# A change to a kernel

A Trainium2 kernel in raw Bass. Each change is traced through the code before it is run; then its result is given, and at the end why.

## The inputs

From the reference program:

~~~python
D_MODEL = 1024
BATCH = 1
SEQ = 1024
DEPTH = 1
DEC_BATCH = 8
DEC_SEQ = 4
PAST_LEN = 4096
PAGE_SIZE = 128
A_HEADS = 8
A_KV_HEADS = 2
A_HEAD_DIM = 64
IDX_HEADS = 4
IDX_DIM = 64
TOPK_MAX = 256
B_HEADS = 4
B_HEAD_DIM = 64
MEM_TOKENS = 256
MEM_HEADS = 4
MEM_HEAD_DIM = 128
D_FF = 2816
CONV_W = 3
NUM_BUCKETS = 32
MAX_DISTANCE = 128
Q_BLOCK = 128
EPS = 1e-6
A_Q = A_HEADS * A_HEAD_DIM
A_KV = A_KV_HEADS * A_HEAD_DIM
IDX_Q = IDX_HEADS * IDX_DIM
B_QK = B_HEADS * 2 * B_HEAD_DIM
B_V = B_HEADS * 2 * B_HEAD_DIM
GROUP_WIDTHS = (A_Q, A_KV, A_KV, IDX_Q, IDX_DIM, IDX_HEADS, B_QK, B_QK, B_V)
D_IN = sum(GROUP_WIDTHS)
MIX_WIDTH = A_Q + B_V
N_BIAS_HEADS = A_HEADS + B_HEADS
MEM_W = MEM_HEADS * MEM_HEAD_DIM
kernel_name = 'hybrid_dsa_diffattn_decoder_step'
~~~

The reference program's inputs, by name, type and shape:

~~~text
x_prompt: float32 [1, 1024, 1024]
x_sample: float32 [8, 4, 1024]
mem_prompt: float32 [1, 256, 1024]
cache_a_k: float32 [1, 320, 128, 2, 64]
cache_a_v: float32 [1, 320, 128, 2, 64]
cache_idx_k: float32 [1, 320, 128, 64]
cache_b_k: float32 [1, 320, 128, 4, 2, 64]
cache_b_v: float32 [1, 320, 128, 4, 128]
cache_mem_k: float32 [1, 8, 256, 4, 128]
cache_mem_v: float32 [1, 8, 256, 4, 128]
state_ffn_conv: float32 [1, 8, 2, 2816]
page_table: int32 [8, 32]
rel_bias: float32 [32, 12]
norm_mix: float32 [1, 1024]
w_in: float32 [1, 1024, 2628]
a_q_norm: float32 [1, 64]
a_k_norm: float32 [1, 64]
b_q_norm: float32 [1, 64]
b_k_norm: float32 [1, 64]
diff_lambda: float32 [1, 4, 64]
diff_subln: float32 [1, 128]
w_out: float32 [1, 1024, 1024]
norm_mem_x: float32 [1, 1024]
norm_mem_src: float32 [1, 1024]
w_mem_q: float32 [1, 1024, 512]
w_mem_kv: float32 [1, 1024, 1024]
mem_q_norm: float32 [1, 128]
mem_k_norm: float32 [1, 128]
w_mem_o: float32 [1, 512, 1024]
norm_ffn: float32 [1, 1024]
w_up: float32 [1, 1024, 2816]
w_gate: float32 [1, 1024, 2816]
ffn_conv_w: float32 [1, 3, 2816]
ffn_conv_b: float32 [1, 2816]
w_down: float32 [1, 2816, 1024]
~~~

## The kernel

This version passes the check below. Parts that the changes do not touch are left out, as marked.

~~~python
import math
from contextlib import ExitStack
import numpy as np
import concourse.bass as bass
from concourse import mybir
F32 = mybir.dt.float32
BF16 = mybir.dt.bfloat16
I32 = mybir.dt.int32
ACT = mybir.ActivationFunctionType
ALU = mybir.AluOpType
AX = mybir.AxisListType
P = 128
D = 1024
KC = D // P
SEQ = 1024
NB = SEQ // P
DEC_B, DEC_T = 8, 4
NS = DEC_B * DEC_T
NT = NB + 1
# ... lines 20 to 22 left out
TOPK = 256
A_H, A_KV, B_H, HD, IDX_H = 8, 2, 4, 64, 4
MEM, MEM_H, MEM_D = 256, 4, 128
# ... lines 26 to 101 left out
        self.eng, self.sem, self.n = eng, sem, 0
# ... lines 103 to 111 left out
class Stage:
    def __init__(self, nc, ctx, name):
        self.nc, self.ctx, self.name = nc, ctx, name
    def sb(self, n, shape, dt=F32):
        return self.ctx.enter_context(self.nc.sbuf_tensor(f"{self.name}_{n}", shape, dt))
# ... lines 117 to 126 left out
            for s in Stage.ended:
                pool.sem_clear(s)
    Stage.ended.clear()
COL = {}
_n = 0
for _name, _k in (("norm_mix", KC), ("norm_mem_x", KC), ("norm_mem_src", KC), ("norm_ffn", KC),
                  ("a_q", 1), ("b_q", 1), ("mem_q", 1), ("conv_b", FT), ("conv_w", 3 * FT)):
# ... lines 134 to 143 stand in the diff
    HEADS = 12
    SAMPLE = HEADS + 1
    def __init__(self, nc, ctx, io, M, K):
        self.nc, self.io, self.M, self.K = nc, io, M, K
        S = Stage(nc, ctx, "setup")
        self.rows = S.sb("rows", [NCOL, P])
        work, score = M.top.work[:].rearrange("p a n -> p (a n)"), M.top.score
# ... lines 151 to 158 left out
        M.const_setup = place(io["consts"].shape[1] - M.const.shape[1])
# ... lines 160 to 165 left out
        self.first, self.loaded = S.sem("first"), S.sem("loaded")
# ... lines 167 to 171 left out
    def first_loads(self, sp):
        M, io = self.M, self.io
        def load(dst, src):
            sp.dma_start(dst, src).then_inc(self.first, 16)
            self.n_first += 16
        def rowload(name, src, k):
            load(self.rows[COL[name]:COL[name] + k, :], src.rearrange("(k p) -> k p", p=P))
        load(M.ident[:], io["ident"][:])
        rowload("norm_mix", io["norm_mix"][0], KC)
        rowload("norm_mem_x", io["norm_mem_x"][0], KC)
        rowload("norm_mem_src", io["norm_mem_src"][0], KC)
        rowload("norm_ffn", io["norm_ffn"][0], KC)
        for e in range(2):
            load(self.rows[COL["a_q"]:COL["a_q"] + 1, 64 * e:64 * e + 64], io["a_q_norm"][:])
            load(self.rows[COL["b_q"]:COL["b_q"] + 1, 64 * e:64 * e + 64], io["b_q_norm"][:])
        load(self.rows[COL["mem_q"]:COL["mem_q"] + 1, :], io["mem_q_norm"][:])
        rowload("conv_b", io["ffn_conv_b"][0], FT)
        load(self.rows[COL["conv_w"]:COL["conv_w"] + 3 * FT, :], io["ffn_conv_w"][0].rearrange("w (k p) -> (w k) p", p=P))
    def other_loads(self, sp):
        M, io = self.M, self.io
# ... lines 192 to 205 left out
    def turn_columns(self, pe):
        pe.wait_ge(self.first, self.n_first)
        self.nc.tensor.transpose(self.M.PS[:, 4, 0:NCOL], self.rows[:], self.K("ident")[0:NCOL, 0:NCOL]
                                 ).then_inc(self.cols_tr, 1)
    def columns(self, dve):
        nc, M = self.nc, self.M
# ... lines 212 to 219 left out
        for n in ("a_q", "b_q"):
            link(nc.vector.tensor_scalar(M.cols[:, COL[n]:COL[n] + 1], M.cols[:, COL[n]:COL[n] + 1],
# ... lines 222 to 232 left out
        nc, M, K = self.nc, self.M, self.K
# ... lines 234 to 249 left out
    def act(self, eng, s):
        nc, M = self.nc, self.M
        h = s - 1
        if 0 <= h < self.HEADS:
# ... lines 254 to 256 left out
            nc.scalar.copy(self.toe[:, h % 4, :], M.PS[:, 3, 0:3 * P]).then_inc(self.bias_cp, 1)
# ... lines 258 to 260 left out
    def dve(self, eng, s, room):
        nc, M, K = self.nc, self.M, self.K
# ... lines 263 to 271 left out
        if s == 0:
# ... lines 273 to 275 left out
            nc.vector.tensor_reduce(self.lam2, self.lamw, axis=AX.X, op=ALU.add).then_inc(self.lam_ready, 1)
# ... lines 277 to 292 left out
        if s == 4:
            eng.wait_ge(self.lam_exp, 1)
            link(nc.vector.tensor_tensor(self.lam, self.lam2e[:, 0:1], self.lam2e[:, 1:2], ALU.subtract))
            link(nc.vector.tensor_scalar(M.neg_lam[:], self.lam, LAM0, -1.0, ALU.add, ALU.mult))
            link(nc.vector.tensor_scalar(M.branch_coef[:], K("branch")[:, 1:2], M.neg_lam[:], None, ALU.mult))
            link(nc.vector.tensor_tensor(M.branch_coef[:], M.branch_coef[:], K("branch")[:, 0:1], ALU.add))
            link(nc.vector.tensor_scalar(M.gain_sub[:], M.gain_sub[:], 1.0 - LAM0, None, ALU.mult))
        if 2 <= s < 5:
# ... lines 301 to 304 left out
            for i in range(1, rk):
                link(nc.vector.scalar_tensor_tensor(ix, pages[:, :, i], K(f"page_{n}")[:, i:i + 1], ix,
                                                    ALU.mult, ALU.add))
            link(nc.vector.tensor_scalar(ix, ix, float(PAGE // rk), K(f"sub_{n}"), ALU.mult, ALU.add))
            link(nc.vector.tensor_copy(table[:], ix))
        if s == self.SAMPLE + 1:
            eng.wait_ge(self.samp_mm, 1)
            for k in range(2):
                o = k * (P + NS)
                link(nc.vector.tensor_copy(M.bias_s[:, k, :], M.PS[:, 3, o:o + P]))
                for g in range(2):
                    link(nc.vector.tensor_tensor(M.bias_new[:, k, g, :], M.PS[:, 3, o + P:o + P + NS],
                                                 K(f"new_mask{g}"), ALU.add))
def norm_transpose_stage(nc, M, K, name, X, tiles, out, col, wait_x=None, begin=None, io=None):
    with ExitStack() as ctx:
# ... lines 320 to 327 left out
        with nc.Block() as block:
# ... lines 329 to 346 left out
            def _(pool):
                if begin:
                    pool.wait_ge(begin.chain, 1)
                for t in tiles:
                    n = rows_of(t)
                    pool.wait_ge(sq_done, t + 1)
                    nc.gpsimd.tensor_scalar(ms[0:n, t:t + 1], ss[0:n, t:t + 1], 1.0 / D, EPS,
                                            ALU.mult, ALU.add).then_inc(ms_done, 1)
# ... lines 355 to 358 left out
            def _(dve):
                def evacuate(t):
                    n = rows_of(t)
                    dve.wait_ge(tr_done, t + 1)
                    for b in range(2):
                        last = nc.vector.tensor_tensor(
                            out[:, 4 * b:4 * b + 4, t * P:t * P + n],
                            M.PS[:, 2 * (t % 2) + b, 0:4 * n].rearrange("p (c n) -> p c n", c=4),
                            M.cols[:, col + 4 * b:col + 4 * b + 4].unsqueeze(2).to_broadcast([P, 4, n]), ALU.mult)
                    last.then_inc(evac_done, 1)
# ... lines 369 to 393 left out
def projection_stage(nc, M, K, name, XT, kc, tiles, w_dram, chunks, w=None, sq=None, beside=None):
    steps = [(j, t) for j in range(len(chunks)) for t in tiles]
# ... lines 396 to 398 left out
    normed = lambda s: count(s, lambda c: c.norm is not None)
# ... lines 400 to 403 left out
    with ExitStack() as ctx:
# ... lines 405 to 410 left out
        M.nat, M.kd = nat, kd
# ... lines 412 to 419 left out
        mm_done, act_done, ss_done, ms_done, rstd_done, nat_done, nat_mul, tr_done, evac_done = (
            S.sem(n) for n in ("mm_done", "act_done", "ss_done", "ms_done", "rstd_done", "nat_done",
                               "nat_mul", "tr_done", "evac_done"))
        sides = beside(S, evac_done) if beside else []
        def wait_nat(eng, s):
            c = chunks[steps[s][0]]
            if c.norm:
                eng.wait_ge(nat_mul, normed(s + 1))
            if c.gains:
                eng.wait_ge(nat_done, count(s + 1, lambda c: c.gains is not None))
        with nc.Block() as block:
            @block.sync
            def _(sp):
                def load(j):
                    if j >= 2:
                        sp.wait_ge(mm_done, (j - 1) * T)
                    c = chunks[j]
                    if j == 0:
                        for x, first in enumerate(w_first):
                            sp.dma_start(w[:, 0, 2 * x:2 * x + 2, 0:c.width],
                                         w_dram[2 * x * P:(2 * x + 2) * P, c.off:c.off + c.width]
                                         .rearrange("(k p) n -> p k n", p=P)).then_inc(first, 16)
# ... lines 442 to 461 left out
            def _(pe):
# ... lines 463 to 477 left out
                for s, (j, t) in enumerate(steps):
# ... lines 479 to 481 left out
                    if s >= 3:
                        pe.wait_ge(act_done, s - 2)
                        if normed(s - 2):
                            pe.wait_ge(nat_mul, normed(s - 2))
# ... lines 486 to 491 left out
                    last.then_inc(mm_done, 1)
# ... lines 493 to 499 left out
            def _(act):
                def evacuate(s):
                    j, t = steps[s]
                    c = chunks[j]
                    if c.sources is None:
                        return
                    k = turned(s)
                    act.wait_ge(tr_done, k + 1)
                    for dst, src, gain in c.targets(t, rows_of(t), M.PS[:, 4 + k % 2, :]):
                        if gain is None:
                            last = nc.scalar.copy(dst, src)
                        else:
                            last = nc.scalar.activation(dst, src, ACT.Copy, scale=gain)
                    last.then_inc(evac_done, 1)
                for s, (j, t) in enumerate(steps):
                    c, n = chunks[j], rows_of(t)
                    act.wait_ge(mm_done, s + 1)
                    ps = M.PS[0:n, s % 3, :]
                    last = None
                    if c.norm:
                        if s >= 2 and normed(s - 1):
                            act.wait_ge(ss_done, normed(s - 1))
# ... lines 522 to 537 left out
            def _(pool):
                k = 0
                for s, (j, t) in enumerate(steps):
# ... lines 541 to 546 left out
                    nc.gpsimd.tensor_scalar(ms[0:n, s % 2, 0:h], ss[0:n, s % 2, 0:h], 1.0 / c.norm[1], EPS,
                                            ALU.mult, ALU.add).then_inc(ms_done, 1)
# ... lines 549 to 552 left out
            def _(dve):
                def sums(s, k):
# ... lines 555 to 558 left out
                    nc.vector.tensor_reduce(ss[0:n, s % 2, 0:cols // hd],
                                            sq[0:n, s % 2, 0:cols].rearrange("p (h d) -> p h d", d=hd),
                                            axis=AX.X, op=ALU.add).then_inc(ss_done, 1)
# ... lines 562 to 604 left out
class BlockScores:
    def __init__(self, nc, M, K, S, evac_done, step0):
        self.nc, self.M, self.K = nc, M, K
# ... lines 608 to 620 left out
        nc, M = self.nc, self.M
# ... lines 622 to 631 left out
    def act(self, eng, s):
        if not self.piece(s):
            return
        nc, M = self.nc, self.M
        n, i, k, a, b = self.piece(s)
        eng.wait_ge(self.i_done, n + 1)
        for y in range(2):
            if n:
                eng.wait_ge(self.used, 2 * n - 1 + y)
            nc.scalar.activation(self.relu[:, y, 0:b - a], M.PS[:, 6 + y, 0:b - a], ACT.Relu,
                                 scale=HD ** -0.5 * IDX_H ** -0.5).then_inc(self.relu_done, 1)
# ... lines 643 to 645 left out
        nc, M = self.nc, self.M
# ... lines 647 to 670 left out
        self.first = TOPK // P
# ... lines 672 to 675 left out
        self.steps = self.search()
# ... lines 677 to 843 left out
        last = nc.tensor.matmul(out[:, a:b], K("ident"), bias[:, a + o:b + o], start=False, stop=True,
                                skip_group_check=True)
    return last
def prompt_differential_stage(nc, io, M, K):
# ... lines 848 to 864 left out
    with ExitStack() as ctx:
# ... lines 866 to 885 left out
        with nc.Block() as block:
# ... lines 887 to 943 left out
            def _(act):
# ... lines 945 to 955 left out
                for what, n in order:
                    for x, blocks in enumerate(groups(what, n)):
# ... lines 958 to 967 left out
                        nc.scalar.copy(dst, src).then_inc(pt_ready, 1)
# ... lines 969 to 980 left out
            def _(pool):
                for n in range(N):
                    x = slice(n % 2, n % 2 + 1)
                    pool.wait_ge(o_sq, n + 1)
                    nc.gpsimd.tensor_scalar(oms[:, x], oss[:, x], 1.0 / (2 * HD), eps[:, x], ALU.mult,
                                            ALU.add).then_inc(o_ms, 1)
# ... lines 987 to 991 left out
            def _(dve):
# ... lines 993 to 1009 left out
                for n, (i, h) in enumerate(heads):
# ... lines 1011 to 1020 left out
                    nc.vector.scalar_tensor_tensor(comb[:, n % 2, 0:nk], p1, r, p0, ALU.mult,
                                                   ALU.add).then_inc(comb_done, 1)
# ... lines 1023 to 1030 left out
    steps, n = [], 0
# ... lines 1032 to 1036 left out
def prompt_selective(nc, M, K, S):
    steps = selective_steps()
    first, mask_at = TOPK // P, M.top.at
# ... lines 1040 to 1092 left out
    def turned(eng, copy, n, i, e):
        for x in range(1 if i < 4 else 2):
            k0, k1 = 4 * x, min(4 * x + 4, i + 1)
            eng.wait_ge(t_done[e], turned_before(n) + x + 1)
            copy(pt[:, e, k0:k1, :], slot(e, k0 * P, k1 * P).rearrange("p (k q) -> p k q", q=P)).then_inc(pt_done[e], 1)
    def act(eng):
        for step in steps:
# ... lines 1100 to 1109 left out
            elif step[0] == "V":
                _, n, i, p = step
                eng.wait_ge(v_done, n + 1)
                nc.scalar.copy(M.QTA[:, p, i * P:(i + 1) * P], M.PS[:, 0, 0:P]).then_inc(out_done, 1)
# ... lines 1114 to 1176 left out
class Walk:
# ... lines 1178 to 1182 left out
        self.steps = []
# ... lines 1184 to 1204 left out
    def first(self, n):
# ... lines 1206 to 1217 left out
        return sum(not self.first(m) for m in range(n))
# ... lines 1219 to 1224 left out
def sample_attention(nc, io, M, K, S):
    walk = Walk()
    chunks, steps, fill = walk.chunks, walk.steps, walk.fill
# ... lines 1228 to 1255 left out
    cut = S.sb("cut", [P, 2])
# ... lines 1257 to 1266 left out
    def pool(eng):
# ... lines 1268 to 1304 left out
        nc.gpsimd.tensor_scalar(oms[:], oss[:], 1.0 / (2 * HD), EPS, ALU.mult, ALU.add).then_inc(o_ms, 1)
# ... lines 1306 to 1314 left out
    def pe(eng):
# ... lines 1316 to 1320 left out
        def index(n_i, h, g, a4):
            for j in range(4):
                eng.wait_ge(loaded[0][4 * g + j], 16 * (h + 1))
                t = bank(("i", h, g, a4, j))
                for q in range(4):
                    a = 4 * a4 + q
                    last = nc.tensor.transpose(t[:, q * P:(q + 1) * P], kv[:, 4 * g + j, a * P:(a + 1) * P], K("ident"))
                last.then_inc(t_full, 1)
            eng.wait_ge(t_read, fill["i", h, g, a4, 3] + 1)
            if n_i:
                eng.wait_ge(relu_done, n_i)
            else:
                eng.wait_ge(w_ready, 1)
            if h and g == 0 and a4 == 0:
                eng.wait_ge(sc_done, h)
            for e in range(2):
                s = slice(64 * e, 64 * e + 64)
                for j in range(4):
                    last = nc.tensor.matmul(M.PS[32 * j:32 * j + 32, L0 + e, :], M.QBI[s, 4 * g + j, :],
                                            kt[s, j, 0:CH], start=True, stop=True)
            last.then_inc(i_done, 1)
# ... lines 1342 to 1444 left out
        def outputs(n):
# ... lines 1446 to 1450 left out
            if n and walk.first(n):
                eng.wait_ge(mixed, walk.news.index(n - 1) + 1)
# ... lines 1453 to 1492 left out
    def act(eng):
        def turned(key, dst):
            x = fill[key]
            eng.wait_ge(t_full, x + 1)
            nc.scalar.copy(dst, M.PS[0:dst.shape[0], T0 + x % 2, 0:dst.shape[1]]).then_inc(t_read, 1)
        def relu(dst, src, n_i):
            eng.wait_ge(i_done, n_i + 1)
            nc.scalar.activation(dst, src, ACT.Relu, scale=HD ** -0.5 * IDX_H ** -0.5).then_inc(relu_done, 1)
# ... lines 1501 to 1510 left out
        for step in steps:
# ... lines 1512 to 1518 left out
            elif step[0] == "I":
# ... lines 1520 to 1522 left out
                nc.scalar.copy(score[s, 0:SEGW], M.PS[s, L0:L1 + 1, :].rearrange("p b n -> p (b n)")).then_inc(sc_done, 1)
# ... lines 1524 to 1538 left out
    def dve(eng):
        link = Chain(eng, chain)
        def cuts():
# ... lines 1542 to 1559 left out
            nc.vector.tensor_reduce(cut_t[:, :, 1], work[0:NS, 0:SEGS * TOPK].rearrange("p (s n) -> p s n", s=SEGS),
                                    axis=AX.X, op=ALU.add).then_inc(cut_ready, 1)
# ... lines 1562 to 1586 left out
        for step in steps:
            if step[0] == "I" and step[1] == NCI - 1:
                eng.wait_ge(sc_mm, NCI + 1)
                eng.wait_ge(sc_done, NCI)
                nc.vector.tensor_tensor(score[96:128, SEGW:SEGW + NS], M.PS[96:128, L1, 0:NS], K("idx_mask")[96:128],
                                        ALU.add).then_inc(sc_done, 1)
# ... lines 1593 to 1595 left out
            elif step[0] == "s":
# ... lines 1597 to 1602 left out
                if walk.first(n):
                    nc.vector.tensor_reduce(nmax[:, x], M.PS[:, L0, 0:w], axis=AX.X, op=ALU.max,
                                            negate=True).then_inc(st_done, 1)
                else:
                    link(nc.vector.tensor_reduce(cmax[:], M.PS[:, L0, 0:w], axis=AX.X, op=ALU.max, negate=True))
# ... lines 1608 to 1611 left out
            elif step[0] == "o":
# ... lines 1613 to 1617 left out
                if walk.first(n):
# ... lines 1619 to 1621 left out
                else:
                    eng.wait_ge(a_ready, walk.rescaled(n) + 1)
                    link(nc.vector.scalar_tensor_tensor(tot[:], tot[:], alpha[:, x], csum[:, x], ALU.mult, ALU.add))
                    eng.wait_ge(pv_done, n + 1)
                    nc.vector.scalar_tensor_tensor(oacc[:, 0:kw], oacc[:, 0:kw], alpha[:, x], M.PS[:, L1, 0:kw],
                                                   ALU.mult, ALU.add).then_inc(o_done, 1)
# ... lines 1628 to 1644 left out
            elif step[0] == "f":
                n = step[1]
                f = walk.news.index(n)
# ... lines 1648 to 1652 left out
                else:
                    nc.vector.tensor_tensor(part, M.PS[0:NS, L1, :], part, ALU.add).then_inc(mixed, 1)
# ... lines 1655 to 1658 left out
        nc.vector.tensor_reduce(oss[:], osq[:].rearrange("p (h d) -> p h d", h=4), axis=AX.X, op=ALU.add).then_inc(o_ss, 1)
# ... lines 1660 to 1682 left out
def residual_stage(nc, M, K, name, lhs, kc, w_dram, ncol, store=None, spare=None):
    tiles = [0, 1, NB] + list(range(2, NB))
    steps = [(q, t) for q in range(D // ncol) for t in tiles]
    with ExitStack() as ctx:
        S = Stage(nc, ctx, name)
        w = (S.sb("w", [P, kc, ncol]), spare)
        fold = S.sb("fold", [P, NS])
        quarter = S.sb("quarter", [P, 2, ncol])
        w_loaded = [S.sem(f"w_loaded{i}") for i in range(2)]
        first_at = [kc * x // 4 for x in range(5)]
        w_first = [S.sem(f"w_first{i}") for i in range(4)]
        mm_done, added, stored = S.sem("mm_done"), S.sem("added"), S.store_sem("stored")
        q_mm, q_read, fold_ready = S.sem("q_mm"), S.sem("q_read"), S.sem("fold_ready")
        with nc.Block() as block:
            @block.sync
            def _(sp):
                def load(q):
                    if q >= 2:
                        sp.wait_ge(mm_done, (q - 1) * NT)
# ... lines 1702 to 1705 left out
                    for x, first in enumerate(w_first):
                        c0, c1 = first_at[x:x + 2]
                        sp.dma_start(w[0][:, c0:c1], rows[:, c0:c1]).then_inc(first, 16)
                load(0)
                n = 0
                for s, (q, t) in enumerate(steps):
                    if t == 0 and q + 1 < D // ncol:
                        load(q + 1)
                    if store is not None:
                        sp.wait_ge(added, s + 1)
# ... lines 1716 to 1720 left out
            def _(pe):
                def quarters(q):
                    if q >= 2:
                        pe.wait_ge(q_read, q - 1)
                    for c in range(kc):
                        j = c % 4
                        last = nc.tensor.matmul(M.PS[32 * j:32 * j + 32, 4 + q % 2, 0:ncol], lhs(c, NB),
                                                w[q % 2][:, c, :], start=(c < 4), stop=(c + 4 >= kc))
                    last.then_inc(q_mm, 1)
                for s, (q, t) in enumerate(steps):
                    if t == 0 and q:
                        pe.wait_ge(w_loaded[q % 2], 16 * ((q + 1) // 2))
                    if s >= 4:
                        pe.wait_ge(added, s - 3)
                    if t == NB:
                        pe.wait_ge(q_read, q + 1)
                        if q == 0:
                            pe.wait_ge(fold_ready, 3)
                        last = nc.tensor.matmul(M.PS[0:NS, s % 4, 0:ncol], fold[:], quarter[:, q % 2, :],
                                                start=True, stop=True)
                    else:
                        for c in range(kc):
                            if s == 0 and c in first_at:
                                pe.wait_ge(w_first[first_at.index(c)], 16)
                            last = nc.tensor.matmul(M.PS[:, s % 4, 0:ncol], lhs(c, t), w[q % 2][:, c, :],
                                                    start=(c == 0), stop=(c == kc - 1))
                    last.then_inc(mm_done, 1)
                    if t == 0:
                        quarters(q)
            @block.scalar
            def _(act):
                for q in range(D // ncol):
                    act.wait_ge(q_mm, q + 1)
                    if q >= 2:
                        act.wait_ge(mm_done, (q - 2) * NT + tiles.index(NB) + 1)
                    nc.scalar.copy(quarter[:, q % 2, :], M.PS[:, 4 + q % 2, 0:ncol]).then_inc(q_read, 1)
            @block.vector
            def _(dve):
                for j in range(1, 4):
                    if j >= 2:
                        dve.wait_ge(fold_ready, j - 1)
                    nc.vector.tensor_tensor(fold[:], K("ident")[:, 0:NS] if j == 1 else fold[:],
                                            K("ident")[:, NS * j:NS * (j + 1)], ALU.add).then_inc(fold_ready, 1)
                for s, (q, t) in enumerate(steps):
                    n = rows_of(t)
                    dve.wait_ge(mm_done, s + 1)
                    x = M.X[0:n, t, q * ncol:(q + 1) * ncol]
# ... lines 1768 to 1777 stand in the diff
        fold = S.sb("fold", [P, NS])
        quarter = S.sb("quarter", [P, 2, half])
        junk = S.sb("junk", [P, D])
        ss, ms, rstd = (S.sb(n, [P, len(normed)]) for n in ("ss", "ms", "rstd"))
        xs = S.sb("xs", [P, 2, D])
        w_first = [[S.sem(f"w_first{q}_{x}") for x in range(2)] for q in range(2)]
        mm_done, added, q_mm, q_read, fold_ready = (S.sem(n) for n in ("mm_done", "added", "q_mm", "q_read", "fold_ready"))
# ... lines 1785 to 1807 stand in the diff
                    if c % (kc // 2) == 0:
                        pe.wait_ge(w_first[q][c // (kc // 2)], 16)
                def quarters():
                    for q in range(2):
                        for c in range(kc):
                            j = c % 4
                            last = nc.tensor.matmul(M.PS[32 * j:32 * j + 32, 4 + q, :], lhs(c, NB), w[:, q, c, :],
                                                    start=(c < 4), stop=(c + 4 >= kc))
                        last.then_inc(q_mm, 1)
                def turn(k):
                    n = rows(k)
                    pe.wait_ge(scaled, k + 1)
                    if k:
                        pe.wait_ge(evac_done, k)
                    for c in range(KC):
# ... lines 1823 to 1869 stand in the diff
                    n = rows(k)
                    pool.wait_ge(sq_done, k + 1)
                    nc.gpsimd.tensor_scalar(ms[0:n, k:k + 1], ss[0:n, k:k + 1], 1.0 / D, EPS,
                                            ALU.mult, ALU.add).then_inc(ms_done, 1)
                    pool.wait_ge(ms_done, k + 1)
                    nc.gpsimd.tensor_tensor(rstd[0:n, k:k + 1], ms[0:n, k:k + 1], M.neg_half[0:n, 0:1],
                                            ALU.pow).then_inc(rstd_done, 1)
            @block.vector
            def _(dve):
                def scale(k):
                    n = rows(k)
                    dve.wait_ge(rstd_done, k + 1)
                    if k >= 2:
                        dve.wait_ge(tr_done, k - 1)
# ... lines 1884 to 1890 stand in the diff
                    for b in range(2):
                        last = nc.vector.tensor_tensor(
                            out[:, 4 * b:4 * b + 4, t * P:t * P + n],
                            M.PS[:, 6 + b, 0:4 * n].rearrange("p (c n) -> p c n", c=4),
                            M.cols[:, gains + 4 * b:gains + 4 * b + 4].unsqueeze(2).to_broadcast([P, 4, n]), ALU.mult)
                    last.then_inc(evac_done, 1)
                def add(s):
                    t, q = steps[s]
                    n = rows_of(t)
                    dve.wait_ge(mm_done, s + 1)
                    if reload:
                        dve.wait_ge(M.x_loaded[t], 32)
                    x = M.X[0:n, t, q * half:(q + 1) * half]
                    nc.vector.tensor_tensor(x, M.PS[0:n, s % 4, :], x, ALU.add).then_inc(added, 1)
                for j in range(1, 4):
                    if j >= 2:
# ... lines 1907 to 1927 stand in the diff
    return [
        Chunk(0, 512, norm=(512, MEM_D),
              gains=lambda t, n, s: [(M.kd[0:n, s, :].rearrange("p (h d) -> p h d", d=MEM_D),
                                      M.nat[0:n, s, :].rearrange("p (h d) -> p h d", d=MEM_D),
                                      M.gain_mk[0:n].unsqueeze(1).to_broadcast([n, MEM_H, MEM_D]))],
              sources=lambda t, n, s: [M.kd[0:n, s, m * P:(m + 1) * P] for m in range(4)],
# ... lines 1934 to 1938 left out
def memory_chunks_q(M):
    gain = lambda: M.cols[:, COL["mem_q"]:COL["mem_q"] + 1]
# ... lines 1941 to 1947 left out
def memory_prompt_stage(nc, M, K):
    items = [(t, h) for t in range(NB) for h in range(MEM_H)]
    scale = MEM_D ** -0.5
    with ExitStack() as ctx:
# ... lines 1952 to 1961 left out
        with nc.Block() as block:
            @block.tensor
            def _(pe):
# ... lines 1965 to 1979 left out
                for n, (t, h) in enumerate(items):
# ... lines 1981 to 2000 left out
            def _(act):
                def turned_outputs(t):
                    act.wait_ge(ot_tr, t + 1)
                    nc.scalar.copy(M.QTB[:, :, t * P:(t + 1) * P],
                                   M.PS[:, 6 + t % 2, :].rearrange("p (h q) -> p h q", h=4)).then_inc(ot_done, 1)
                for n, (t, h) in enumerate(items):
# ... lines 2007 to 2010 left out
                    nc.scalar.activation(prob[:, n % 2, :], M.PS[:, n % 2, 0:MEM], ACT.Exp, scale=scale,
# ... lines 2012 to 2016 left out
                    nc.scalar.copy(pt[:, n % 2, :], M.PS[:, 2 + n % 2, 0:MEM]).then_inc(pt_ready, 1)
# ... lines 2018 to 2021 left out
            def _(dve):
# ... lines 2023 to 2031 left out
                for n, (t, h) in enumerate(items):
                    m = nm[:, n % 4:n % 4 + 1]
                    dve.wait_ge(s_done, n + 1)
                    link(nc.vector.tensor_reduce(m, M.PS[:, n % 2, 0:MEM], axis=AX.X, op=ALU.max, negate=True))
                    nc.vector.tensor_scalar(m, m, scale, None, ALU.mult).then_inc(nm_done, 1)
# ... lines 2037 to 2041 left out
def memory_sample_stage(nc, io, M, K):
    seqs = list(range(DEC_B))
    scale = MEM_D ** -0.5
    with ExitStack() as ctx:
# ... lines 2046 to 2058 left out
        with nc.Block() as block:
# ... lines 2060 to 2112 left out
            def _(act):
                for b in seqs:
# ... lines 2115 to 2120 left out
                    if b % 4 == 3:
# ... lines 2122 to 2125 left out
                        nc.scalar.copy(pt[:], M.PS[:, 3, 0:2 * P]).then_inc(pt_ready, 1)
            @block.vector
            def _(dve):
                link = Chain(dve, chain)
                for g in range(2):
                    dve.wait_ge(s_done, 4 * (g + 1))
                    link(nc.vector.tensor_reduce(nm[:], M.PS[:, 2, 0:MEM], axis=AX.X, op=ALU.max, negate=True))
                    nc.vector.tensor_scalar(nm[:], nm[:], scale, None, ALU.mult).then_inc(nm_done, 1)
# ... lines 2134 to 2143 left out
def ffn_stage(nc, io, M, K, XT, H):
# ... lines 2145 to 2149 left out
    before = len(Stage.ended)
    with ExitStack() as ctx:
# ... lines 2152 to 2169 left out
        with nc.Block() as block:
# ... lines 2171 to 2192 left out
            def _(pe):
# ... lines 2194 to 2199 left out
                for f in range(FT):
# ... lines 2201 to 2205 left out
                    for x in range(3):
                        if f >= 1:
                            pe.wait_ge(g_read, 3 * (f - 1) + x + 1)
                        for c in range(KC):
                            last = nc.tensor.matmul(M.PS[:, G0 + x, 0:TW], wg[:, f % 2, c, :],
                                                    XT[:, c, x * TW:(x + 1) * TW], start=(c == 0), stop=(c == KC - 1))
# ... lines 2212 to 2215 left out
                    for x in range(3):
                        if f >= 1:
                            pe.wait_ge(h_done, 3 * (f - 1) + x + 1)
                        for c in range(KC):
                            last = nc.tensor.matmul(M.PS[:, U0 + x, 0:TW], wu[:, f % 2, c, :],
                                                    XT[:, c, x * TW:(x + 1) * TW], start=(c == 0), stop=(c == KC - 1))
# ... lines 2222 to 2224 left out
            def _(act):
                act.wait_ge(zeroed, 1)
                for f in range(FT):
# ... lines 2228 to 2232 left out
                    nc.scalar.copy(seqs[:, :, 0:2], M.PS[:, ST, 0:16].rearrange("p (b w) -> p b w", w=2)
                                   ).then_inc(g_ready, 1)
                    for x in range(2):
                        act.wait_ge(g_mm, 3 * f + x + 1)
                        nc.scalar.copy(b[:, 2 + x * TW:2 + (x + 1) * TW], M.PS[:, G0 + x, 0:TW]).then_inc(g_read, 1)
                    act.wait_ge(g_mm, 3 * f + 3)
                    nc.scalar.copy(b[:, 2 + 2 * TW:S0], M.PS[:, G0 + 2, 0:LAST])
                    nc.scalar.copy(seqs[:, :, 2:6], M.PS[:, G0 + 2, LAST:TW].rearrange("p (b t) -> p b t", t=4)
# ... lines 2241 to 2244 left out
                    nc.scalar.copy(tail[:, 0:2], b[:, SEQ:S0])
                    nc.scalar.copy(tail[:, 2:18].rearrange("p (b w) -> p b w", w=2), seqs[:, :, 4:6]
# ... lines 2247 to 2250 left out
            def _(dve):
# ... lines 2252 to 2254 left out
                for f in range(FT):
                    b, o = gb[:, f % 2, :], gc[:, f % 2, 0:WO]
                    cw = lambda j: M.cols[:, COL["conv_w"] + j * FT + f:COL["conv_w"] + j * FT + f + 1]
                    cb = M.cols[:, COL["conv_b"] + f:COL["conv_b"] + f + 1]
                    dve.wait_ge(g_read, 3 * f + 3)
                    dve.wait_ge(g_ready, f + 1)
                    link(nc.vector.tensor_scalar(o, b[:, 0:WO], cw(0), cb, ALU.mult, ALU.add))
                    link(nc.vector.scalar_tensor_tensor(o, b[:, 1:1 + WO], cw(1), o, ALU.mult, ALU.add))
                    nc.vector.scalar_tensor_tensor(o, b[:, 2:2 + WO], cw(2), o, ALU.mult, ALU.add).then_inc(conv_done, 1)
# ... lines 2264 to 2280 left out
def build(nc, io, const_at):
    with ExitStack() as ctx:
        def sb(c, n, shape, dt=F32):
            return c.enter_context(nc.sbuf_tensor(n, shape, dt))
        M = Memory()
# ... lines 2286 to 2288 left out
        M.PS = ctx.enter_context(nc.psum_tensor("PS", [P, 8, 512], F32))
        M.x_loaded = [ctx.enter_context(nc.semaphore(f"x_loaded{t}")) for t in range(NT)]
        M.gathered = [[ctx.enter_context(nc.semaphore(f"gathered{x}_{i}")) for i in range(8)] for x in range(2)]
        M.mem_loaded = ctx.enter_context(nc.semaphore("mem_loaded"))
        M.X = sb(ctx, "X", [P, NT, D])
        M.XT = sb(ctx, "XT", [P, KC, NTOK])
        M.flat = M.XT[:].rearrange("p k n -> p (k n)")
        ncst = max(o + w for n, (_, o, w) in const_at.items() if not for_setup(n))
        M.ident = sb(ctx, "ident_f", [P, P])
        M.cols = sb(ctx, "cols", [P, NCOL])
        M.neg_half = sb(ctx, "neg_half", [P, 16])
        M.bias_scr = nc.dram_tensor("bias_scratch", [12, P * 3 * P], F32)
        M.neg_lam = sb(ctx, "neg_lam", [P, 1])
        M.zero_col = sb(ctx, "zero_col", [P, 1])
# ... lines 2303 to 2309 left out
        with ExitStack() as c1:
# ... lines 2311 to 2320 left out
            with ExitStack() as c2:
# ... lines 2322 to 2336 left out
                with ExitStack() as c3:
# ... lines 2338 to 2341 left out
                    with ExitStack() as c4:
# ... lines 2343 to 2347 left out
                        with ExitStack() as c5:
# ... lines 2349 to 2352 left out
                            norm_transpose_stage(nc, M, K, "n1", M.X, range(NT), M.XT, COL["norm_mix"],
                                                 lambda t: (M.x_loaded[t], 16), setup, io)
                            projection_stage(nc, M, K, "in", M.XT, KC, range(NT), io["w_in"][0], input_chunks(M, io),
                                             M.X[:, 0:8, :].rearrange("p t (e n) -> p (t e) n", n=512)
                                             .rearrange("p (a k) n -> p a k n", a=2),
                                             M.X[:, NB, :].rearrange("p (a n) -> p a n", a=2),
# ... lines 2359 to 2367 left out
                    sample_mix_stage(nc, M, K, "sx", M.mix_s, KC,
                                     lambda c: (M.QTA if c < 4 else M.QTB)[:, c % 4, SEQ:NTOK])
            clear_semaphores(nc)
            M.mem_dram = io["mem_prompt"][0]
            with ExitStack() as c2:
                M.mem_s = sb(c2, "mem_s", [NS, 512])
                M.KMT = sb(c2, "KMT", [P, 4, MEM])
                M.VM = sb(c2, "VM", [P, 2, 512])
                M.QBM = sb(c2, "QBM", [P, 4, DEC_B, 32])
                with ExitStack() as c3:
                    mt = sb(c3, "memT", [P, KC, MEM])
                    with ExitStack() as c4:
# ... lines 2380 to 2386 stand in the diff
                        def _(dve):
                            nc.vector.memset(M.QBM[:], 0.0)
                    projection_stage(nc, M, K, "kv", mt, KC, range(2), io["w_mem_kv"][0], memory_chunks_kv(M, io))
                    projection_stage(nc, M, K, "mq", M.XT, KC, range(NT), io["w_mem_q"][0], memory_chunks_q(M))
                memory_prompt_stage(nc, M, K)
                memory_sample_stage(nc, io, M, K)
                sample_mix_stage(nc, M, K, "sm", M.mem_s, 4, lambda c: M.QTB[:, c, SEQ:NTOK])
            residual_norm_stage(nc, M, K, "mo", lambda c, t: M.QTB[:, c, t * P:t * P + rows_of(t)], 4,
                                io["w_mem_o"][0], M.XT, COL["norm_ffn"])
        H = sb(ctx, "H", [P, FT, NTOK])
        ffn_stage(nc, io, M, K, M.XT, H)
        def store(t, a, b):
            if t < NB:
                return io["y_p"][0, t * P:(t + 1) * P, a:b], M.X[:, t, a:b]
            return io["y_s"].rearrange("b t d -> (b t) d")[:, a:b], M.X[0:NS, NB, a:b]
        residual_stage(nc, M, K, "dn", lambda c, t: H[:, c, t * P:t * P + rows_of(t)], FT, io["w_down"][0], 256, store,
                       M.flat[:, 0:FT * 256].rearrange("p (k n) -> p k n", k=FT))
INPUTS = ["x_prompt", "x_sample", "mem_prompt", "cache_a_k", "cache_a_v", "cache_idx_k", "cache_b_k", "cache_b_v",
          "cache_mem_k", "cache_mem_v", "state_ffn_conv", "page_table", "rel_bias", "norm_mix", "w_in", "a_q_norm",
          "a_k_norm", "b_q_norm", "b_k_norm", "diff_lambda", "diff_subln", "w_out", "norm_mem_x", "norm_mem_src",
# ... lines 2407 to 2423 left out
    io = {n: nc.dram_tensor(n, a.shape, mybir.dt.from_np(a.dtype), kind="ExternalInput").ap()
          for n, a in arrays.items()}
# ... lines 2426 to 2429 left out
~~~

## The check

Each version is built for the chip and then run in the instruction-level simulator with its race detector on. The run must end, and the outputs must be finite and agree with the reference within bounds. A version can fail by a data race, a semaphore race, a deadlock, NaN or inf, wrong values, a read of memory that it has not written, or a refusal by the build. The simulator fills memory that was never written with NaN and refuses most reads of bytes that still belong to an earlier tile.

## Change 1, to the kernel above

~~~diff
--- before.py
+++ after.py
@@ -134,10 +134,12 @@
     COL[_name] = _n
     _n += _k
 NCOL = _n
-def load_x(eng, io, M):
-    for t in range(NB):
-        eng.dma_start(M.X[:, t, :], io["x_prompt"][0, t * P:(t + 1) * P, :]).then_inc(M.x_loaded[t], 16)
-    eng.dma_start(M.X[0:NS, NB, :], io["x_sample"].rearrange("b t d -> (b t) d")).then_inc(M.x_loaded[NB], 16)
+def load_x(eng, io, M, a=0, b=NT):
+    for t in range(a, b):
+        if t < NB:
+            eng.dma_start(M.X[:, t, :], io["x_prompt"][0, t * P:(t + 1) * P, :]).then_inc(M.x_loaded[t], 16)
+        else:
+            eng.dma_start(M.X[0:NS, NB, :], io["x_sample"].rearrange("b t d -> (b t) d")).then_inc(M.x_loaded[NB], 16)
 def head_bias(M, a, b):
     return bass.AP(M.bias_scr, P - 1, [[3 * P - 1, P], [P * 3 * P, 12], [1, 2 * P]])[:, a:b, :]
 class Setup:
@@ -1768,10 +1770,13 @@
                     nc.vector.tensor_tensor(x, M.PS[0:n, s % 4, 0:ncol], x, ALU.add).then_inc(added, 1)
 def residual_norm_stage(nc, M, K, name, lhs, kc, w_dram, XT, col, reload=None, mem=None):
     half = D // 2
-    tiles = [0, 1, NB] + list(range(2, NB))
-    steps = [(t, q) for t in tiles for q in range(2)]
-    normed = [("mem", t) for t in range(2 if mem else 0)] + [("x", t) for t in tiles]
-    first = len(normed) - NT
+    steps = [(t, q) for q in range(2) for t in range(4)] + [(t, q) for t in (4, NB, 5, 6, 7) for q in range(2)]
+    normed = [("x", t, steps.index((t, 1))) for t in (0, 1, 2, 3, 4, NB, 5, 6, 7)]
+    if mem:
+        normed[4:4] = [("mem", t, 8) for t in range(2)]
+    END = len(steps) + 4
+    def due(s):
+        return [k for k, (what, t, whole) in enumerate(normed) if whole == s]
     with ExitStack() as ctx:
         S = Stage(nc, ctx, name)
         w = S.sb("w", [P, 2, kc, half])
@@ -1785,23 +1790,23 @@
         sq_done, ms_done, rstd_done, scaled, tr_done, evac_done = (S.sem(n) for n in (
             "sq_done", "ms_done", "rstd_done", "scaled", "tr_done", "evac_done"))
         def source(k):
-            what, t = normed[k]
+            what, t = normed[k][0:2]
             return mem[0][:, t, :] if what == "mem" else M.X[0:rows_of(t), t, :]
         def rows(k):
-            what, t = normed[k]
+            what, t = normed[k][0:2]
             return P if what == "mem" else rows_of(t)
         with nc.Block() as block:
             @block.sync
             def _(sp):
                 w_rows = w_dram.rearrange("(k p) n -> p k n", p=P)
-                if mem:
-                    sp.dma_start(mem[0][:], M.mem_dram.rearrange("(t p) d -> p t d", p=P)).then_inc(M.mem_loaded, 16)
                 for q in range(2):
                     for x in range(2):
                         c = slice(x * kc // 2, (x + 1) * kc // 2)
                         sp.dma_start(w[:, q, c, :], w_rows[:, c, q * half:(q + 1) * half]).then_inc(w_first[q][x], 16)
-                if reload:
-                    reload(sp)
+                    if reload:
+                        reload(sp, *((0, 2) if q == 0 else (2, NT)))
+                if mem:
+                    sp.dma_start(mem[0][:], M.mem_dram.rearrange("(t p) d -> p t d", p=P)).then_inc(M.mem_loaded, 16)
             @block.tensor
             def _(pe):
                 def weights(q, c):
@@ -1823,47 +1828,46 @@
                         last = nc.tensor.transpose(M.PS[:, 6 + c // 4, (c % 4) * n:(c % 4 + 1) * n],
                                                    xs[0:n, k % 2, c * P:(c + 1) * P], K("ident")[0:n, 0:n])
                     last.then_inc(tr_done, 1)
-                for s, (t, q) in enumerate(steps):
-                    if s >= 4:
-                        pe.wait_ge(added, s - 3)
-                    if t == NB:
-                        pe.wait_ge(q_read, q + 1)
-                        pe.wait_ge(fold_ready, 3)
-                        last = nc.tensor.matmul(M.PS[0:NS, s % 4, :], fold[:], quarter[:, q, :], start=True, stop=True)
-                    else:
-                        for c in range(kc):
-                            if s < 2:
-                                weights(q, c)
-                            last = nc.tensor.matmul(M.PS[:, s % 4, :], lhs(c, t), w[:, q, c, :],
-                                                    start=(c == 0), stop=(c == kc - 1))
-                    last.then_inc(mm_done, 1)
-                    if s == 1:
-                        quarters()
-                        for k in range(first):
-                            turn(k)
-                    if q == 1 and s >= 5:
-                        turn(first + s // 2 - 2)
-                turn(first + NT - 2)
-                turn(first + NT - 1)
+                for s in range(END):
+                    if s < len(steps):
+                        t, q = steps[s]
+                        if s >= 4:
+                            pe.wait_ge(added, s - 3)
+                        if t == NB:
+                            pe.wait_ge(q_read, q + 1)
+                            pe.wait_ge(fold_ready, 3)
+                            last = nc.tensor.matmul(M.PS[0:NS, s % 4, :], fold[:], quarter[:, q, :], start=True,
+                                                    stop=True)
+                        else:
+                            for c in range(kc):
+                                if t == 0:
+                                    weights(q, c)
+                                last = nc.tensor.matmul(M.PS[:, s % 4, :], lhs(c, t), w[:, q, c, :],
+                                                        start=(c == 0), stop=(c == kc - 1))
+                        last.then_inc(mm_done, 1)
+                        if s == 7:
+                            quarters()
+                    for k in due(s - 3):
+                        turn(k)
             @block.scalar
             def _(act):
                 def square(k):
-                    what, t = normed[k]
+                    what, t = normed[k][0:2]
                     if what == "mem":
                         act.wait_ge(M.mem_loaded, 16)
                     else:
-                        act.wait_ge(added, 2 * (k - first) + 2)
+                        act.wait_ge(added, normed[k][2] + 1)
                     if k:
                         act.wait_ge(sq_done, k)
                     nc.scalar.activation(junk[0:rows(k), :], source(k), ACT.Square,
                                          accum_out=ss[0:rows(k), k:k + 1]).then_inc(sq_done, 1)
-                for k in range(first):
-                    square(k)
-                for q in range(2):
-                    act.wait_ge(q_mm, q + 1)
-                    nc.scalar.copy(quarter[:, q, :], M.PS[:, 4 + q, :]).then_inc(q_read, 1)
-                for k in range(first, len(normed)):
-                    square(k)
+                for s in range(END):
+                    if s == 8:
+                        for q in range(2):
+                            act.wait_ge(q_mm, q + 1)
+                            nc.scalar.copy(quarter[:, q, :], M.PS[:, 4 + q, :]).then_inc(q_read, 1)
+                    for k in due(s):
+                        square(k)
             @block.gpsimd
             def _(pool):
                 for k in range(len(normed)):
@@ -1884,7 +1888,7 @@
                     nc.vector.tensor_scalar(xs[0:n, k % 2, :], source(k), rstd[0:n, k:k + 1], None,
                                             ALU.mult).then_inc(scaled, 1)
                 def evacuate(k):
-                    what, t = normed[k]
+                    what, t = normed[k][0:2]
                     n = rows(k)
                     out, gains = (mem[2], mem[1]) if what == "mem" else (XT, col)
                     dve.wait_ge(tr_done, k + 1)
@@ -1907,21 +1911,13 @@
                         dve.wait_ge(fold_ready, j - 1)
                     nc.vector.tensor_tensor(fold[:], K("ident")[:, 0:NS] if j == 1 else fold[:],
                                             K("ident")[:, NS * j:NS * (j + 1)], ALU.add).then_inc(fold_ready, 1)
-                for k in range(first):
-                    scale(k)
-                for i in range(NT):
-                    add(2 * i)
-                    add(2 * i + 1)
-                    if i == 0:
-                        for k in range(first):
-                            evacuate(k)
-                    else:
-                        scale(first + i - 1)
-                    if i >= 2:
-                        evacuate(first + i - 2)
-                scale(first + NT - 1)
-                evacuate(first + NT - 2)
-                evacuate(first + NT - 1)
+                for s in range(END + 1):
+                    if s < len(steps):
+                        add(s)
+                    for k in due(s - 2):
+                        scale(k)
+                    for k in due(s - 4):
+                        evacuate(k)
 def memory_chunks_kv(M, io):
     mk = io["p_mem_k"][0, 0].rearrange("m h d -> m (h d)")
     mv = io["p_mem_v"][0, 0].rearrange("m h d -> m (h d)")
@@ -2380,7 +2376,7 @@
                         mem = sb(c4, "mem", [P, 2, D])
                         residual_norm_stage(
                             nc, M, K, "wo", lambda c, t: (M.QTA if c < 4 else M.QTB)[:, c % 4, t * P:t * P + rows_of(t)],
-                            KC, io["w_out"][0], M.XT, COL["norm_mem_x"], lambda eng: load_x(eng, io, M),
+                            KC, io["w_out"][0], M.XT, COL["norm_mem_x"], lambda eng, a, b: load_x(eng, io, M, a, b),
                             (mem, COL["norm_mem_src"], mt))
                     with nc.Block() as block:
                         @block.vector
~~~

### Trace

1. Hunks in the diff's order.
- `load_x` takes a range `a..b`; it touches `M.X[:, t, :]` and `M.x_loaded[t]`.
- `residual_norm_stage` gets a new `steps`, a new `normed` of triples, `END`, and `due(s)`; `first` is gone.
- `source` and `rows` unpack `normed[k][0:2]`.
- sync queue: loads of `w` halves q=0, q=1 with `reload` in two parts between and after, the `mem` load last; semaphores `w_first`, `x_loaded`, `mem_loaded`.
- PE: new loop over `END`, PSUM banks `s % 4`, 4 and 5 (quarters), 6 and 7 (turn); `mm_done`, `added`, `tr_done`, `scaled`, `evac_done`.
- ACT: `square` waits for `normed[k][2] + 1`; quarter copies move to s == 8.
- DVE: `add(s)`, then `scale` for `due(s - 2)`, then `evacuate` for `due(s - 4)`.
- the `reload` lambda takes `a, b`.

2. The tables. NB = 8, NT = 9. `steps`: s=0..3 are (0,0)..(3,0); 4..7 are (0,1)..(3,1); 8,9 are tile 4; 10,11 are NB; 12,13 tile 5; 14,15 tile 6; 16,17 tile 7. Length is 18, `END` is 22. With `mem`, `normed` by k: 0..3 are x0..x3 with whole 4,5,6,7; 4 and 5 are mem0 and mem1, both with whole 8; 6 is x4 (9), 7 is NB (11), 8 is x5 (13), 9 is x6 (15), 10 is x7 (17). That is 11 entries, and `due` returns them in increasing k. The last turn is at s=20 and the last evacuation at s=21; `END` and `END + 1` cover both.

3. Loads. Does the split `reload` cover each tile once? q=0 gives (0,2), q=1 gives (2,9): nine tiles, once each. `add` waits for `M.x_loaded[t]` at 32, which is 16 from the setup load plus 16 here. `square` for mem waits for `mem_loaded` at 16. The lambda passes `a, b` through, and calls elsewhere with three arguments get 0..NT. No waits were attached to the old order on the sync queue, so none is lost here.

4. PE weights. The old guard was `s < 2`, the new one is `t == 0`, giving s=0 (q=0) and s=4 (q=1). Both halves of each q are waited on before their first read. Steps 1..3 read q=0 weights only, steps 5..7 q=1 weights after s=4. `quarters()` after s=7 reads both. Covered.

5. Matmul banks. Bank `s % 4` is rewritten at s after `added >= s - 3`, so `add(s - 4)` has read it. For s=4 the wait is `added >= 1`. Good.

6. ACT. `square(0)` at s=4 waits `added >= 5`. Tile 0 is whole after add(0) and add(4), and DVE adds run in s order with increments, so count 5 includes both. `square(3)` waits for 8. At s=8 ACT takes `q_mm` 1 and 2; PE issues quarters after s=7, whose only waits are already met. Then squares 4 and 5 follow. NB on PE at s=10 waits `q_read >= 1`, and at s=11 `q_read >= 2`; ACT reaches those copies after square(3), which needs only added 8. No cycle there.

7. Now turn, scale and evacuate, run by hand with `mem`. The guards: turn(k) has `pe.wait_ge(scaled, k + 1)` and `if k: pe.wait_ge(evac_done, k)`; scale(k) has `if k >= 2: dve.wait_ge(tr_done, k - 1)`; evacuate(k) has `dve.wait_ge(tr_done, k + 1)`.
- DVE s=6: add(6), scale(0). s=7: add(7), scale(1), scaled=2.
- PE s=7: mm 7, quarters, turn(0); tr_done=1.
- PE s=8: mm 8, turn(1) needs scaled 2, evac_done 1. DVE s=8: add(8), scale(2) needs tr_done 1, evacuate(0), evac_done=1. turn(1) runs, tr_done=2.
- PE s=9: mm 9, turn(2) needs scaled 3, evac_done 2. DVE s=9: add(9), scale(3) needs tr_done 2, evacuate(1), evac_done=2. turn(2) runs, tr_done=3.

8. s=10, where two mem tiles fall due together.
- PE s=10: NB matmul, then `due(7)` = [3], turn(3): scaled >= 4 is met; it waits `evac_done >= 3`, which evacuate(2) supplies.
- DVE s=10: add(10) is met by mm 10. Then `due(8)` = [4, 5]: scale(4) needs tr_done >= 3, met. scale(5) needs `tr_done >= 4`, which only turn(3) supplies. `due(6)` = [2], evacuate(2), stands after scale(5) in the DVE code.

Is there another increment that could rescue it? tr_done gets one increment per turn (`last.then_inc(tr_done, 1)` after the c loop), so turns 0..2 give exactly 3. evac_done gets one per evacuate, so evacuates 0 and 1 give 2. PE code is in order, so turn(3) is the fourth. Neither count can advance.

9. Thus DVE waits at tr_done >= 4 with the value 3, and PE waits at evac_done >= 3 with the value 2. Each is held by the other; no timing changes this, since both waits sit in fixed program order. ACT stops later too: square(6) needs added 10, met, while square(7) needs added 12, which DVE never gives.

10. Would the old order have met this? There the mem tiles were k=0 and 1, whose scale has no tr_done wait. Placing two entries with the same `whole` at k=4,5 is what makes scale(5) demand turn(3) ahead of evacuate(2).

11. The call without `mem` ("mo"): k=4 is x4 (whole 9), so scale(4) is at s=11, after evacuate(2) at s=10. turn(3) can then run, and scale(4) needs tr_done 3. That call has no such cycle, but it comes after "wo" in `build`.

12. Other hazards before s=10: xs slot k%2 is guarded by tr_done k-1; banks 6 and 7 by evac_done. XT is written by evacuate while lhs reads QTA/QTB, separate tensors. `mem[2]` is mt. Nothing earlier fails.

13. Weighing: the cycle of step 8 is in the "wo" call, is certain on every schedule, and is reached before any output is stored from later stages. No earlier race or unwritten read was found. The forecast is a deadlock between the tensor and vector queues.

Verdict before the run: it deadlocks (chance of passing: 2 in 100).

### Result

The version deadlocked.

~~~text
DeadlockException: Deadlock detected!
simulate(): machine quiescent with 32 timeline(s) still parked — deadlock:
  core 0 I-14701: parked on SemWait { wait: SyncWait { sync_type: semaphore, id: 243, ant_name: Some("wo_evac_done"), wait_mode: sem_ge_imm, wait_value: Some(3), wait_reg: None }, receive_overhead_ns: 29 }
  core 0 I-14864: parked on SemWait { wait: SyncWait { sync_type: semaphore, id: 234, ant_name: Some("wo_added"), wait_mode: sem_ge_imm, wait_value: Some(12), wait_reg: None }, receive_overhead_ns: 4 }
  core 0 I-14906: parked on SemWait { wait: SyncWait { sync_type: semaphore, id: 238, ant_name: Some("wo_sq_done"), wait_mode: sem_ge_imm, wait_value: Some(8), wait_reg: None }, receive_overhead_ns: 35 }
[cut]
~~~

## Trying a fix

Steps 8 and 9 found this fault. wo_evac_done >= 3 is turn(3) on PE, wo_added >= 12 is square(7) on ACT, and wo_sq_done >= 8 is the Pool loop at k=7. Step 8's shared whole of 8 is split here, since merely swapping scale and evacuate after `add(s)` would strand turn(5).

~~~diff
--- before.py
+++ after.py
@@ -1774,5 +1774,6 @@
     normed = [("x", t, steps.index((t, 1))) for t in (0, 1, 2, 3, 4, NB, 5, 6, 7)]
     if mem:
-        normed[4:4] = [("mem", t, 8) for t in range(2)]
+        for t in range(2):
+            normed.insert(4 + 2 * t, ("mem", t, 8 + 2 * t))
     END = len(steps) + 4
     def due(s):
~~~

The wholes become 4 to 11, 13, 15 and 17, distinct and rising with k. Each step then holds at most one scale, turn and evacuation: at s=10, scale(4) needs tr_done 3, and evacuate(2) frees turn(3). x4 becomes k=5 and mem1 k=6, while xs slots and statistics columns still follow k. The last evacuation remains at s=21. The remaining risk is a race in the reordered loads, hidden by the deadlock; none shows in the printed lines. Chance of passing: 91 in 100.

The patched version passed the check.

The run confirms that this count cycle was the fault and that no second one lay behind it in the simulator; the patched version was not run on a chip. The patch cures the fault: it adds no wait, keeps the new step order and the split loads, and only moves mem1 two steps later, behind x4. A whole of 12 for mem1, placed after NB, would also keep the values distinct.

## Why change 1 failed

The deciding rule comes from the two slot waits: `scale(k)` needs `turn(k-2)`, and that needs `evacuate(k-3)`. So `evacuate(k-3)` must stand before `scale(k)` in the vector queue. The old loop kept this by calling `scale(first + i - 1)` and `evacuate(first + i - 2)` once per pass, after both mem tiles had been evacuated.

By the code, a chip would hang too (not run): the waits can never be met. The Trainium skill's "Debugging Trainium Hangs" lists an unsatisfiable set of semaphore waits among the usual causes.

The trace in hindsight. The forecast was right, and by the real cause. Step 8 decided it, and its counts hold when recounted, as do the 18 steps and 11 entries of step 2. Step 9's account of ACT is confirmed by the message. Step 11's reading that "mo" has no such cycle, and step 3's acceptance of the split loads, fit the patched version's pass in the simulator. Step 3's setup load of `x_loaded` and its calls elsewhere with three arguments stand in left-out lines; the deadlock rests on none of these.

To carry over. When a software pipeline is rescheduled by a table of due steps, check every step at which two items fall due together: run each queue in program order and see whether the second item's buffer wait needs a release that the same queue issues later, or one that another queue can issue only after this queue has moved on.
